# A change to a kernel

A Trainium2 kernel in Tile. Each change is traced through the code before it is run; then its result is given, and at the end why.

## The inputs

From the reference program:

~~~python
D_MODEL = 2048
BATCH = 1
SEQ = 256
DEPTH = 1
MIX_WIDTH = D_MODEL
ATTN_WIDTH = MIX_WIDTH // 2
LRU_WIDTH = MIX_WIDTH - ATTN_WIDTH
HEAD_DIM = 64
N_Q_HEADS = ATTN_WIDTH // HEAD_DIM
N_KV_HEADS = 4
Q_PER_KV = N_Q_HEADS // N_KV_HEADS
WINDOW = 128
BLOCK = 128
ROPE_THETA = 10000.0
LRU_BLOCK = 64
N_LRU_BLOCKS = LRU_WIDTH // LRU_BLOCK
CONV_WIDTH = 4
CONV_PAD_LEFT = 2
CONV_PAD_RIGHT = CONV_WIDTH - 1 - CONV_PAD_LEFT
LRU_C = 8.0
PEER_HEADS = 8
PEER_QDIM = 256
PEER_HALF = PEER_QDIM // 2
N_KEYS = 128
N_EXPERTS = N_KEYS * N_KEYS
PEER_TOPK = 16
PEER_CHUNK = 128
EPS = 1e-6
NEG = -1e30
Q_COLS = N_Q_HEADS * HEAD_DIM
KV_COLS = N_KV_HEADS * HEAD_DIM
IN_COLS = Q_COLS + 2 * KV_COLS + 2 * LRU_WIDTH
MLA_HEADS = 8
Q_LORA = 512
KV_LORA = 512
QK_NOPE = 128
QK_ROPE = 64
V_DIM = 128
Q_BLOCK = 128
DIL_HEADS = 8
DIL_DIM = 128
DIL_PATTERNS = ((128, 1), (512, 4), (2048, 16))
DIL_BLOCK = 64
N_BRANCH = 2
D_FF = -(-8 * D_MODEL // (3 * 256)) * 256
RMS_EPS = 1e-6
def setup_inputs(seed=0):
    out = dict(first_inputs(seed))
    for name, value in second_inputs(seed + 1).items():
        if name != "x":
            out[name + "_2"] = value
    return out
def setup_inputs(seed=0):
    import zlib
    import numpy as np
    out = dict(_drawn_inputs(seed))
    spreads = {}
    factors = {'sink': 8.0,
     'fwd_ba': 8.0,
     'fwd_bx': 8.0,
     'bwd_ba': 8.0,
     'bwd_bx': 8.0,
     'g_attn_out': 4.418,
     'g_lru_out': 5.018,
     'g_ffn': 8.0,
     'g_mix_2': 2.932,
     'b_gate_2': 8.0,
     'g_cq_2': 8.0,
     'g_ckv_2': 6.142,
     'g_q_nope_2': 8.0,
     'g_q_rope_2': 8.0,
     'g_k_nope_2': 8.0,
     'g_k_rope_2': 8.0,
     'g_q_dil_2': 8.0,
     'g_k_dil_2': 8.0,
     'g_ffn_2': 5.591}
    for name, (base, spread) in spreads.items():
        noise = np.random.default_rng([zlib.crc32(name.encode()), seed]).standard_normal(out[name].shape)
        drawn = base * np.exp(spread * noise) if base else spread * noise
        out[name] = __import__('jax').numpy.asarray(drawn.astype(out[name].dtype))
    for name, factor in factors.items():
        out[name] = (out[name] * factor).astype(out[name].dtype)
    return out
~~~

## The kernel

This version passes the check below. Parts that the changes do not touch are left out, as marked.

~~~python
from contextlib import ExitStack, contextmanager
import numpy as np
import concourse.bacc as bacc
import concourse.bass as bass
import concourse.tile as tile
from concourse import mybir
from concourse._compat import with_exitstack
from concourse.bass_utils import run_bass_kernel_spmd
# ... lines 9 to 14 stand in the diff
ALU = mybir.AluOpType
AX = mybir.AxisListType
P = 128
T = 256
D = 2048
EPS = 1e-6
WB = 4
NEG = -1e30
# ... lines 23 to 29 left out
for _n, _w in _VECS:
    VO[_n] = _o
    _o += _w
NV = _o
_ROWS = [("sink", 16), ("g_qr", 64), ("g_kr", 64), ("g_final", 2048), ("b_gate", 4096)]
RO = {}
_o = 0
for _n, _w in _ROWS:
# ... lines 38 to 43 stand in the diff
    V, S, G, TE = nc.vector, nc.scalar, nc.gpsimd, nc.tensor
    def pool(name, bufs=1, space=None, stack=ctx):
        kw = {"space": space} if space is not None else {}
        return stack.enter_context(tc.tile_pool(name=name, bufs=bufs, **kw))
    const = pool("const")
    wp = pool("wp")
    xp = pool("xp")
    pp = pool("pp", 8, bass.MemoryType.PSUM)
    dp = pool("dp", 1, bass.MemoryType.DRAM)
    sm = pool("sm", 2)
    def bank(name="bk"):
        tg, nb = {"lin": ("lin", 3), "tp": ("tp", 2), "sc": ("sc", 2), "z": ("sc", 2)}.get(name, ("x", 1))
        return pp.tile([P, 512], F32, tag=tg, name=name, bufs=nb)
    def small(shape, name, dt=F32, bufs=2):
        return sm.tile(shape, dt, tag=name, name=name, bufs=bufs)
# ... lines 59 to 61 left out
    ones = const.tile([P, 1], F32, tag="ones", name="ones")
    G.memset(ones, 1.0)
    vec = const.tile([P, NV], F32, tag="vec", name="vec")
    S.dma_start(vec, A["vecs"])
    rope = const.tile([P, 2, 2, 64], F32, tag="rope", name="rope")
    S.dma_start(rope, A["rope"])
    rows = const.tile([P, 144], F32, tag="rows", name="rows")
    S.dma_start(rows, A["rows"][0:144].partition_broadcast(P))
    sinkp = const.tile([P, 16], F32, tag="sinkp", name="sinkp")
    V.tensor_copy(sinkp.rearrange("p (g e j) -> p g e j", e=2, j=2),
                  rows[:, 0:16].rearrange("p (g j e) -> p g e j", e=2, j=2))
# ... lines 73 to 84 stand in the diff
            for c in range(0, 1024, step):
                r, q = raw[:, e * 1024 + c:e * 1024 + c + step], slice(c, c + step)
                S.activation(h[:, q], r, AF.Copy)
                V.tensor_sub(l[:, q], r, h[:, q].bitcast(F32))
# ... lines 89 to 94 stand in the diff
        TE.matmul(ps, lhsT=xl, rhs=wh, start=False, stop=stop)
    def linear(w, n, xt, kts, kbase=0, before=None):
        ps = [bank("lin"), bank("lin")]
        for kt in kts:
            if before is not None:
                before(kt)
            wh, wl = wtile(w[n, kt], 512 if before is not None and kt == kts[0] else 2048)
            for e, tt in ((0, 0), (0, 1), (1, 0), (1, 1)):
                for k in (2 * e, 2 * e + 1):
                    xh, xl = xt(4 * (kt - kbase) + k)
                    t = slice(tt * P, (tt + 1) * P)
                    mm3(ps[tt], xh[:, t], xl[:, t], wh[k], wl[k],
                        kt == kts[0] and k == 0, kt == kts[-1] and k == 3)
        return ps
    def split(ps, hi, lo, g):
        if g is None:
            S.activation(hi, ps, AF.Copy)
            V.tensor_tensor(lo, ps, hi.bitcast(F32), op=ALU.subtract)
        else:
            S.activation(hi, ps, AF.Copy, scale=g)
            V.scalar_tensor_tensor(lo, ps, g, hi.bitcast(F32), op0=ALU.mult, op1=ALU.subtract)
    def tsplit(src, st, j0, n, gcol):
        for j in range(j0, j0 + n, 2):
            ps = bank("tp")
            for jj in range(2):
                for tt in range(2):
                    TE.transpose(ps[:, jj * T + tt * P:jj * T + (tt + 1) * P], src(tt, j + jj), ident)
# ... lines 122 to 124 left out
    def rsqrt(dst, src, n, scale):
        v = small([P, n], f"rs_v{n}")
        i = small([P, n], f"rs_i{n}", I32)
        t = small([P, n], f"rs_t{n}")
        V.tensor_scalar(v, src, scale, EPS, op0=ALU.mult, op1=ALU.add)
        V.tensor_scalar(i, v.bitcast(I32), 1, None, op0=ALU.logical_shift_right)
        V.tensor_scalar(dst.bitcast(I32), i, -1, 0x5F3759DF, op0=ALU.mult, op1=ALU.add)
        for _ in range(3):
            V.tensor_tensor(t, dst, dst, op=ALU.mult)
            V.scalar_tensor_tensor(t, t, -0.5, v, op0=ALU.mult, op1=ALU.mult)
            V.scalar_tensor_tensor(dst, t, 1.5, dst, op0=ALU.add, op1=ALU.mult)
    def junk():
        return small([P, 512], "junk", mybir.dt.bfloat16, bufs=1)
    def sqt():
        return small([P, 512], "sqt", bufs=2)
    def chunk_sq(dst, n):
        for tt in range(2):
            S.activation(junk(), xs[:, tt, n * 512:(n + 1) * 512], AF.Square,
                         accum_out=dst[:, tt, n:n + 1])
    class St:
        def __init__(self, pl, n, name):
# ... lines 146 to 148 left out
            while k < n:
                m = min(8, n - k)
                if m == 8:
                    self.t.append((pl.tile([P, 8, T], F32R, tag="st", name=name + "h"),
                                   pl.tile([P, 8, T], F32R, tag="st", name=name + "l"), 0))
                else:
                    b = pl.tile([P, 8, T], F32R, tag="st", name=name)
                    self.t.append((b, b, 4))
# ... lines 157 to 163 left out
    def rope_apply(dst1, dst2, x, sc, tt, H):
# ... lines 165 to 178 left out
    b1, s1 = ExitStack(), ExitStack()
# ... lines 180 to 183 left out
    maskb = ap_.tile([P, 2, T], F32, tag="mask", name="mask", bufs=1)
# ... lines 185 to 189 left out
        for tt in range(2):
# ... lines 191 to 201 left out
    S.activation(ey, ab, AF.Exp, scale=-1.0)
    den = lp.tile([P, 16], F32, tag="sp_d", name="sp_d")
    V.tensor_scalar(den, ey, 2.0, None, op0=ALU.add)
    V.reciprocal(den, den)
    V.tensor_tensor(ey, ey, den, op=ALU.mult)
    V.tensor_tensor(den, ey, ey, op=ALU.mult)
# ... lines 208 to 210 left out
        V.tensor_tensor(ser, ser, den, op=ALU.mult)
        V.tensor_scalar(ser, ser, 1.0 / (2 * k + 1), None, op0=ALU.add)
    V.tensor_tensor(ser, ser, ey, op=ALU.mult)
    V.tensor_scalar(ab, lam, -1.0, 0.0, op0=ALU.mult, op1=ALU.max)
    spc = lp.tile([P, 16], F32, tag="spc", name="spc")
    V.scalar_tensor_tensor(spc, ser, 2.0, ab, op0=ALU.mult, op1=ALU.add)
# ... lines 217 to 221 left out
    def lru_half(c, ps):
        xr = [None, None]
        for tt in range(2):
# ... lines 225 to 245 left out
        for d in range(2):
            rt = lp.tile([P, 4, T], F32, tag="rt", name="rt")
# ... lines 248 to 276 left out
            af, uf = a.rearrange("p a t -> p (a t)"), it.rearrange("p a t -> p (a t)")
# ... lines 278 to 287 left out
        lru_half(c, linear(WIN, c, xt, range(4), before=load_x if c == 0 else None))
    yl = St(stp, 8, "yl")
    ssl = small([P, 2, 2], "ssl")
    for c in range(2):
        ps = linear(WIN, 2 + c, xt, range(4))
        xg = []
        for tt in range(2):
# ... lines 295 to 315 left out
        V.tensor_reduce(ssl[:, :, c], sst[:, 0:16].rearrange("p (a b) -> p a b", a=2)[:, :, 0:4],
                        axis=AX.X, op=ALU.add)
    ssl1 = small([P, 2], "ssl1")
    V.tensor_reduce(ssl1, ssl, axis=AX.X, op=ALU.add)
    rl = small([P, 2], "rl")
    rsqrt(rl, ssl1, 2, 1.0 / 1024)
    ps = linear(WIN, 4, xt, range(4))
# ... lines 323 to 325 left out
    for tt in range(2):
# ... lines 327 to 357 left out
    def attn1(c, f, tt, qT):
# ... lines 359 to 361 left out
        for e in range(2):
            ps = bank("sc")
            b = slice(e * 64, e * 64 + 64)
            for j in range(2):
                TE.matmul(ps[:, j * T:(j + 1) * T], lhsT=qT[b, 2 * f + j, tt * P:(tt + 1) * P],
                          rhs=kT[b, g, :], start=True, stop=True)
            V.tensor_tensor(s[:, 2 * e:2 * e + 2, :], ps.rearrange("p (a t) -> p a t", a=2),
                            maskb[:, tt, :].unsqueeze(1).to_broadcast([P, 2, T]), op=ALU.add)
        nm = small([P, 4], "nm1")
        V.tensor_reduce(nm, s, axis=AX.X, op=ALU.max)
        sk = sinkp[:, h0:h0 + 4]
        V.tensor_tensor(nm, nm, sk, op=ALU.max)
        V.tensor_scalar(nm, nm, -1.0, None, op0=ALU.mult)
        l = small([P, 4], "l1")
        for h in range(4):
            S.activation(s[:, h, :], s[:, h, :], AF.Exp, bias=nm[:, h:h + 1], accum_out=l[:, h:h + 1])
        e = small([P, 4], "e1")
        V.tensor_tensor(e, sk, nm, op=ALU.add)
        S.activation(e, e, AF.Exp)
        V.tensor_tensor(l, l, e, op=ALU.add)
        ob = bank("ob")
# ... lines 383 to 386 left out
        for j in range(2):
            xh, xl = ya(h0 // 2 + j)
            t = slice(tt * P, (tt + 1) * P)
            split(ob[:, j * P:(j + 1) * P], xh[:, t], xl[:, t], vcol("g_attn", h0 // 2 + j))
        for j in range(2):
            TE.matmul(ob[:, T:T + 1], lhsT=sq[:, j * P:(j + 1) * P], rhs=ones, start=j == 0, stop=j == 1)
        V.tensor_copy(ssa[:, tt, g:g + 1], ob[:, T:T + 1])
    for c in range(2):
        ps = linear(WIN, 5 + c, xt, range(4))
        qsb = []
        for tt in range(2):
# ... lines 398 to 400 left out
            qsb.append(q)
        qT = ap_.tile([P, 4, T], F32, tag="qT", name="qT", bufs=2)
        for j in range(0, 4, 2):
            tp = bank("tp")
            for jj in range(2):
                for tt in range(2):
                    TE.transpose(tp[:, jj * T + tt * P:jj * T + (tt + 1) * P],
                                 qsb[tt][:, 2 * (j + jj):2 * (j + jj) + 2, :].rearrange("p a d -> p (a d)"),
                                 ident)
            S.activation(qT[:, j:j + 2, :], tp.rearrange("p (a t) -> p a t", a=2), AF.Copy, scale=0.125)
# ... lines 411 to 413 left out
    ssa1 = small([P, 2], "ssa1")
    V.tensor_reduce(ssa1, ssa, axis=AX.X, op=ALU.add)
    ra = small([P, 2], "ra")
    rsqrt(ra, ssa1, 2, 1.0 / 1024)
    def resid(n, ps, r):
        for tt in range(2):
            x = xs[:, tt, n * 512:(n + 1) * 512]
            if r is None:
                V.tensor_tensor(x, ps[tt], x, op=ALU.add)
            else:
                V.scalar_tensor_tensor(x, ps[tt], r[:, tt:tt + 1], x, op0=ALU.mult, op1=ALU.add)
    for n in range(4):
        resid(n, linear(A["w_out"], n, yl, range(2, 4), 2), rl)
    ss1 = small([P, 2, 4], "ssx")
    x1t = St(stp, 16, "x1t")
    for n in range(4):
        resid(n, linear(A["w_out"], n, ya, range(0, 2)), ra)
        tsplit(lambda tt, j: xs[:, tt, j * P:(j + 1) * P], x1t, 4 * n, 4, lambda j: vcol("g_ffn", j))
        chunk_sq(ss1, n)
    ss1s = small([P, 2], "ss2")
    V.tensor_reduce(ss1s, ss1, axis=AX.X, op=ALU.add)
# ... lines 435 to 450 stand in the diff
    for n in range(4):
        ps = linear(A["w_pq"], n, x1t, range(4))
        qs = []
        for tt in range(2):
            q = rq.tile([P, 512], F32, tag="rq", name="rq", bufs=2)
            S.activation(q, ps[tt], AF.Copy, scale=r1[:, tt:tt + 1])
            qs.append(q)
        qT = rq.tile([P, 4, T], F32, tag="rqT", name="rqT", bufs=1)
        for j in range(0, 4, 2):
            tp = bank("tp")
            for jj in range(2):
                for tt in range(2):
                    TE.transpose(tp[:, jj * T + tt * P:jj * T + (tt + 1) * P],
                                 qs[tt][:, (j + jj) * P:(j + jj + 1) * P], ident)
            S.activation(qT[:, j:j + 2, :], tp.rearrange("p (a t) -> p a t", a=2), AF.Copy)
        for tt in range(2):
            ps = bank("sc")
            for j in range(4):
                TE.matmul(ps[:, j * P:(j + 1) * P], lhsT=qT[:, j, tt * P:(tt + 1) * P],
                          rhs=subk[:, 4 * n + j, :], start=True, stop=True)
            V.tensor_copy(ssb[tt][:, 4 * n:4 * n + 4, :], ps.rearrange("p (a k) -> p a k", a=4))
    r2p.close()
    low0 = tc.cur_priority
    low = [low0 + 200000]
    tc.cur_priority = low[0]
    @contextmanager
    def prompt():
        low[0] = tc.cur_priority
        tc.cur_priority = low0
# ... lines 480 to 524 stand in the diff
                                op=ALU.mult)
                V.tensor_reduce(kf[:, h, :], eq, axis=AX.X, op=ALU.add)
            dec.append(kf)
        ps = bank("sc")
        with prompt():
            for j, a in enumerate((g, dec[0], dec[1])):
                TE.transpose(ps[:, j * P:(j + 1) * P], a.rearrange("p a b -> p (a b)"), ident)
        t = slice(tt * P, (tt + 1) * P)
        V.tensor_copy(gT[:, t], ps[:, 0:P])
        V.tensor_copy(i1T[:, t], ps[:, P:2 * P])
# ... lines 535 to 550 stand in the diff
                    with prompt():
                        for m, g in enumerate((gTh, gT)):
                            S.activation(og[:, m, :], o1[:, k, :], AF.Copy, scale=g[:, t + k:t + k + 1])
                        TE.matmul(ps[:, (k - k0) * T:(k - k0 + 1) * T], lhsT=oh[:, k, :],
                                  rhs=og.rearrange("p a b -> p (a b)"), start=True, stop=True)
                pv = ps.rearrange("p (k m i) -> p m i k", k=2, m=2)
                gh = gp.tile([P, P, 2], F32, tag="gh", name="gh", bufs=2)
# ... lines 558 to 565 stand in the diff
        ps = linear(A["u"], n, x1t, range(4))
        act = []
        for tt in range(2):
            a = up.tile([P, 512], F32, tag="act", name="act", bufs=2)
            S.activation(a, ps[tt], AF.Gelu_apprx_tanh, scale=r1[:, tt:tt + 1])
            act.append(a)
        aT = up.tile([P, 4, T], F32, tag="actT", name="actT", bufs=2)
        for j in range(0, 4, 2):
            tp = bank("tp")
            for jj in range(2):
                for tt in range(2):
# ... lines 577 to 583 stand in the diff
    stp = pool("st2", 8, stack=s2)
    v1 = ExitStack()
    vp = pool("vph", 2, stack=v1)
    gfb = vp.tile([P, D], F32, tag="gfb", name="gfb", bufs=1)
    o = RO["g_final"][0]
    nc.sync.dma_start(gfb, A["rows"][o:o + D].partition_broadcast(P))
    acc = [[None] * 2 for _ in range(4)]
# ... lines 591 to 630 stand in the diff
    rf, rm, r12 = small([P, 2], "rf"), small([P, 2], "rm"), small([P, 2], "r12")
    for c in range(4):
        chunk_sq(ssp, c)
    V.tensor_reduce(sp1, ssp, axis=AX.X, op=ALU.add)
    rsqrt(rf, sp1, 2, 1.0 / D)
    for c in range(4):
        cs = slice(c * 512, (c + 1) * 512)
        for tt in range(2):
            V.scalar_tensor_tensor(xs[:, tt, cs], xs[:, tt, cs], rf[:, tt:tt + 1], gfb[:, cs],
                                   op0=ALU.mult, op1=ALU.mult)
        chunk_sq(ssq, c)
    V.tensor_reduce(sq1, ssq, axis=AX.X, op=ALU.add)
# ... lines 643 to 648 stand in the diff
    mq = pool("attn2", 1, stack=a2)
    mix[0] = mq
    SgD = dp.tile([2, 8, P, 512], F32, tag="sgd", name="sgd")
    W2 = A["w_in2"]
    def trans(src, n, dst, scale=1.0):
        for j in range(0, n, 2):
            m = min(2, n - j)
            tp = bank("tp")
            for jj in range(m):
                for tt in range(2):
                    TE.transpose(tp[:, jj * T + tt * P:jj * T + (tt + 1) * P], src(tt, j + jj), ident)
            S.activation(dst[:, j:j + m, :], tp[:, 0:m * T].rearrange("p (a t) -> p a t", t=T),
                         AF.Copy, scale=scale)
    def headnorm(ps, H, hd, r):
        n = H * hd
        ss = small([P, 2, H], f"hss{H}")
        for tt in range(2):
            sq = sqt()
            S.activation(sq[:, 0:n], ps[tt], AF.Square, scale=r[:, tt:tt + 1])
            V.tensor_reduce(ss[:, tt, :], sq[:, 0:n].rearrange("p (h d) -> p h d", d=hd), axis=AX.X, op=ALU.add)
        rn = small([P, 2, H], f"hrn{H}")
        rsqrt(rn.rearrange("p a b -> p (a b)"), ss.rearrange("p a b -> p (a b)"), 2 * H, 1.0 / hd)
        res = []
        for tt in range(2):
            y = mp.tile([P, 512], F32, tag="hn", name="hn", bufs=3)[:, 0:n].rearrange(
                "p (h d) -> p h d", d=hd)
            V.scalar_tensor_tensor(y, ps[tt].rearrange("p (h d) -> p h d", d=hd), r[:, tt:tt + 1],
                                   rn[:, tt, :].unsqueeze(2).to_broadcast([P, H, hd]),
                                   op0=ALU.mult, op1=ALU.mult)
            res.append(y)
        return res
    def heads4(ps, c, dst, r, g):
        y = headnorm(ps, 4, P, r)
        trans(lambda tt, j: y[tt][:, j, :], 4, dst[:, 4 * c:4 * c + 4, :], vcol(g))
    def attn_out(s, l, order, vv, st, h0, tt):
        ob = bank("ob")
        softmax_out(s, l, 4, lambda h, kk: vv[:, kk, (h0 + order[h]) * P:(h0 + order[h] + 1) * P],
                    lambda h: ob[:, order[h] * P:(order[h] + 1) * P])
        xh, xl = st.cols(h0, 4)
        t = slice(tt * P, (tt + 1) * P)
        split(ob.rearrange("p (h t) -> p h t", t=P), xh[:, :, t], xl[:, :, t], None)
    def gate(n):
        ps = linear(W2, 8 + n, y1t, range(4))
        bb = mp.tile([P, 512], F32, tag="bb", name="bb", bufs=1)
        o = RO["b_gate"][0] + n * 512
        nc.sync.dma_start(bb, A["rows"][o:o + 512].partition_broadcast(P))
        for tt in range(2):
            z = mp.tile([P, 512], F32, tag="z", name="z", bufs=2)
            V.scalar_tensor_tensor(z, ps[tt], r12[:, tt:tt + 1], bb, op0=ALU.mult, op1=ALU.add)
            S.activation(z, z, AF.Tanh, scale=0.5)
# ... lines 699 to 706 left out
    for c in range(2):
        ps = linear(W2, 4 + c, y1t, range(4))
        for tt in range(2):
            S.activation(vd[:, tt, c * 512:(c + 1) * 512], ps[tt], AF.Copy, scale=r12[:, tt:tt + 1])
    obt = St(stp, 8, "obt")
    for h0 in (0, 4):
        for tt in range(2):
            s = mq.tile([P, 4, T], F32, tag="s2", name="s2", bufs=2)
            for j in range(2):
                bias = mq.tile([P, 2, T], F32, tag="bias", name="bias", bufs=1)
                nc.sync.dma_start(bias, A["bias"][tt, :, h0 + 2 * j:h0 + 2 * j + 2, :])
                ps = bank("sc")
# ... lines 719 to 733 left out
        ps = linear(W2, n, y1t, range(4))
# ... lines 735 to 737 left out
        for tt in range(2):
# ... lines 739 to 760 left out
    for tt in range(2):
# ... lines 762 to 765 left out
    for tt in range(2):
# ... lines 767 to 780 left out
    for tt in range(2):
# ... lines 782 to 784 left out
    va = mq.tile([P, 2, 1024], F32, tag="v2", name="va")
    for c in range(2):
        ps = linear(A["w_ukv"], 2 + c, ckvt, range(1))
        for tt in range(2):
# ... lines 789 to 795 left out
        for tt in range(2):
# ... lines 797 to 820 left out
    for n in range(4):
        pb = linear(A["w_ob"], n, obt, range(2))
        yb = []
        for tt in range(2):
# ... lines 825 to 827 left out
            V.scalar_tensor_tensor(y.rearrange("p a b -> p (a b)"), g, 1.0, pb[tt], op0=ALU.add, op1=ALU.mult)
            yb.append(y)
        pa = linear(A["w_oa"], n, oat, range(2))
        for tt in range(2):
            g = mp.tile([P, 512], F32, tag="z", name="sg", bufs=2)
            nc.sync.dma_start(g, SgD[tt, n])
            V.scalar_tensor_tensor(g, g, 1.0, pa[tt], op0=ALU.add, op1=ALU.mult)
            y = yb[tt].rearrange("p a b -> p (a b)")
            V.tensor_tensor(y, y, g, op=ALU.add)
        tsplit(lambda tt, j: yb[tt][:, j % 4, :], yt, 4 * n, 4, lambda j: 0.5)
    ss3 = small([P, 2, 4], "ssx")
# ... lines 839 to 843 left out
    ss3s = small([P, 2], "ss2")
    V.tensor_reduce(ss3s, ss3, axis=AX.X, op=ALU.add)
    r3 = small([P, 2], "r3")
    rsqrt(r3, ss3s, 2, 1.0 / D)
    m2.close()
    f2 = ExitStack()
    fp = pool("ffn", 1, stack=f2)
    for lo_, hi_ in ((0, 6), (6, 11)):
        at = {}
        for i in range(lo_, hi_):
            pg = linear(A["w_gu"], i, x3t, range(4))
            sil = []
            for tt in range(2):
                z = fp.tile([P, 512], F32, tag="sil", name="sil", bufs=3)
                S.activation(z, pg[tt], AF.Silu, scale=r3[:, tt:tt + 1])
                sil.append(z)
# ... lines 860 to 862 left out
            a = fp.tile([P, 8, T], F32R, tag="at", name="at", bufs=6)
            for j in range(4):
                at[4 * i + j] = (a[:, j, :], a[:, 4 + j, :])
            for j in range(0, 4, 2):
                tp = bank("tp")
                for jj in range(2):
                    for tt in range(2):
                        TE.transpose(tp[:, jj * T + tt * P:jj * T + (tt + 1) * P],
                                     sil[tt][:, (j + jj) * P:(j + jj + 1) * P], ident)
                split(tp.rearrange("p (a t) -> p a t", a=2), a[:, j:j + 2, :], a[:, 4 + j:6 + j, :], None)
        for n in range(4):
            ps = linear(A["w_dn"], n, at.__getitem__, range(lo_, hi_))
            resid(n, ps, None)
            if hi_ == 11:
                for tt in range(2):
                    c = slice(n * 512, (n + 1) * 512)
                    nc.sync.dma_start(out[tt, :, c], xs[:, tt, c])
    f2.close()
    s2.close()
def _tiles(w):
    k, n = w.shape
    return np.ascontiguousarray(
        w.reshape(k // 512, 4, P, n // 512, 512).transpose(3, 0, 2, 1, 4)).reshape(
            n // 512, k // 512, P, 2048)
def _consts():
    inv = (10000.0 ** (-np.arange(32) / 32)).astype(np.float32)
    ang = np.arange(T, dtype=np.float32)[:, None] * inv[None, :]
    rope = np.stack([np.tile(np.cos(ang), 2), np.tile(np.sin(ang), 2)], axis=1).astype(np.float32)
    d = np.abs(np.arange(T)[:, None] - np.arange(T)[None, :])
    mask = np.where(d <= 128, 0.0, NEG).astype(np.float32)
    n = (d <= 64).astype(np.float64) + (d % 4 == 0) + (d % 16 == 0)
    slopes = 2.0 ** -np.arange(1, 9)
    with np.errstate(divide="ignore"):
        lc = np.where(n > 0, np.log(n), 0.0)
    bias = np.where(n[None] > 0, -slopes[:, None, None] * d[None] + lc[None], NEG).astype(np.float32)
# ... lines 898 to 904 stand in the diff
        return a.reshape(-1, P).T
    i = {k: np.asarray(v) for k, v in i.items()}
    i = {k: (v if k in ("x", "g_final") else v[0]) for k, v in i.items()}
    A = _consts()
    A["x"] = i["x"].reshape(2, P, D)
    w = i["w_in"]
    A["w_in"] = _tiles(np.concatenate([w[:, 2560:3584], w[:, 1536:2560], w[:, 1024:1536], w[:, :1024]], axis=1))
    A["w_out"] = _tiles(i["w_out"])
    A["gw"] = np.ascontiguousarray(np.stack(
        [i[n].reshape(8, 2, 64, 64).transpose(1, 2, 0, 3) for n in ("fwd_wa", "fwd_wx", "bwd_wa", "bwd_wx")],
        axis=2))
    v = {
        "g_mix": col(i["g_mix"]), "conv_w": col(i["conv_w"]), "conv_b": col(i["conv_b"]),
        "lru_b": np.concatenate([col(i[n]) for n in ("fwd_ba", "fwd_bx", "bwd_ba", "bwd_bx")], axis=1),
        "lam": np.concatenate([col(i["fwd_lam"]), col(i["bwd_lam"])], axis=1),
# ... lines 920 to 925 left out
    A["vecs"] = np.ascontiguousarray(np.concatenate([v[n] for n, _ in _VECS], axis=1))
    A["rows"] = np.concatenate([i["sink"], i["g_q_rope_2"], i["g_k_rope_2"], i["g_final"], i["b_gate_2"]])
    A["w_pq"] = _tiles(i["w_pq"])
    A["subk"] = np.ascontiguousarray(np.stack([i["sub_k1"], i["sub_k2"]], axis=1).transpose(3, 0, 1, 2)).reshape(P, 16, P)
    A["u"] = np.ascontiguousarray(
# ... lines 931 to 933 left out
    A["w_in2"] = _tiles(np.concatenate([w[:, 1088:4160], w[:, :1024], w[:, 4160:]], axis=1))
    w_kr = w[:, 1024:1088].reshape(16, P, 64).transpose(1, 0, 2)
    A["w_kr"] = np.ascontiguousarray(np.concatenate([w_kr, w_kr], axis=2)).reshape(P, 2048)
    w = i["w_uq_2"].reshape(512, 8, 192)
    A["w_uq"] = _tiles(np.concatenate([w[:, :, :128].reshape(512, 1024), w[:, :, 128:].reshape(512, 512)], axis=1))
    w = i["w_ukv_2"].reshape(512, 8, 256)
    A["w_ukv"] = _tiles(np.concatenate([w[:, :, :128].reshape(512, 1024), w[:, :, 128:].reshape(512, 1024)], axis=1))
    for n, s in (("w_oa", "w_o_mla_2"), ("w_ob", "w_o_dil_2"), ("w_o", "w_o_2"), ("w_gu", "w_gate_up_2"),
                 ("w_dn", "w_down_2")):
        A[n] = _tiles(i[s])
    return A
def kernel(**inputs):
    A = _layout(inputs)
    nc = bacc.Bacc("TRN2", target_bir_lowering=False, num_devices=1)
    aps, arr = {}, {}
    for n, a in A.items():
        a = np.ascontiguousarray(a)
        arr[f"in_{n}_dram"] = a
        aps[n] = nc.dram_tensor(f"in_{n}_dram", a.shape, mybir.dt.from_np(a.dtype), kind="ExternalInput").ap()
# ... lines 953 to 956 left out
    return np.asarray(r.results[0]["out_0_dram"]).reshape(1, T, D)
~~~

## The check

Each version is built for the chip and then run in the instruction-level simulator with its race detector on. The run must end, and the outputs must be finite and agree with the reference within bounds. A version can fail by a data race, a semaphore race, a deadlock, NaN or inf, wrong values, a read of memory that it has not written, or a refusal by the build. The simulator fills memory that was never written with NaN and refuses most reads of bytes that still belong to an earlier tile. Tile gives a tile its slot at its first write; tiles of one tag take their slots in the order in which the code first writes them, while other ready work may be reordered; a deadlock over slots is found when the kernel is built. The race detector takes semaphore waits and drains, with what follows from them, as order. Queue order serves between TensorE's matmuls and transposes, except in the row-tile case below; on another engine it does not order a compute instruction's write after an earlier compute instruction's read, whatever the distance. It also counts as data races, when nothing orders them, two engines on one PSUM bank and 32-partition quadrant, reads included; two matmuls from different row tiles of one tiling mode into one bank and quadrant; and two Pool instructions in which different Q7 cores both read or both write the same 16 partitions, the cores being counted from each operand's start partition. A wait on an engine's compute instruction covers its earlier compute instructions. Most reads of SBUF or PSUM bytes last written under another tensor's name are refused, padding included.

## Change 1, to the kernel above

~~~diff
--- before.py
+++ after.py
@@ -9,6 +9,7 @@
 from concourse.masks import make_identity
 F32 = mybir.dt.float32
 F32R = mybir.dt.float32r
+BF16 = mybir.dt.bfloat16
 I32 = mybir.dt.int32
 U32 = mybir.dt.uint32
 AF = mybir.ActivationFunctionType
@@ -38,6 +39,10 @@
     RO[_n] = (_o, _w)
     _o += _w
 NR = _o
+NA, NB, NC = 40, 31, 31
+CAPA, CAP0, CAP1 = NA * 128, (NA + NB) * 128, (NA + NB + NC) * 128
+NL = NA + NB + NC
+NOWHERE = 127 * 128
 @with_exitstack
 def tile_kernel(ctx: ExitStack, tc: tile.TileContext, A, out):
     nc = tc.nc
@@ -73,12 +78,16 @@
     def vcol(name, j=0):
         o = VO[name] + j
         return vec[:, o:o + 1]
-    def wtile(src, step=2048):
+    def wtile(src, step=2048, rows=None):
         raw = wp.tile([P, 2048], F32, tag="raw", name="raw", bufs=3)
-        for c in range(0, 2048, step):
-            nc.sync.dma_start(raw[:, c:c + step], src[:, c:c + step])
+        if rows is not None:
+            gather(raw, src, rows)
+        else:
+            for c in range(0, 2048, step):
+                nc.sync.dma_start(raw[:, c:c + step], src[:, c:c + step])
+        return halves(raw, min(step, 1024))
+    def halves(raw, step):
         hi, lo = [], []
-        step = min(step, 1024)
         for e in range(2):
             h = wp.tile([P, 1024], F32R, tag="whi", name="whi", bufs=WB)
             l = wp.tile([P, 1024], F32R, tag="wlo", name="wlo", bufs=WB)
@@ -89,6 +98,9 @@
             hi += [h[:, 0:512], h[:, 512:1024]]
             lo += [l[:, 0:512], l[:, 512:1024]]
         return hi, lo
+    def gather(dst, src, rows):
+        G.indirect_dma_start(out=dst, out_offset=None, in_=src,
+                             in_offset=bass.IndirectOffsetOnAxis(ap=rows, axis=0))
     def mm3(ps, xh, xl, wh, wl, start, stop):
         TE.matmul(ps, lhsT=xh, rhs=wh, start=start, stop=False)
         TE.matmul(ps, lhsT=xh, rhs=wl, start=False, stop=False)
@@ -435,16 +447,26 @@
     r1 = small([P, 2], "r1")
     rsqrt(r1, ss1s, 2, 1.0 / D)
     b1.close()
-    ActD = dp.tile([32, P, 1024], F32, tag="actd", name="actd")
-    GD = dp.tile([8, 32, P, P], F32, tag="gd", name="gd")
+    AG = dp.tile([129 * P, 512], F32, tag="ag", name="ag")
+    AGv = AG.rearrange("(i p) (e a t) -> p i e a t", p=P, e=2, a=2)
+    AG2 = AG.rearrange("r (e c) -> (r e) c", e=2)
+    lists = ExitStack()
+    xl_ = lists.enter_context(tc.tile_pool(name="lists", bufs=1, side="right"))
+    idv = xl_.tile([P, NL], U32, tag="idv", name="idv")
+    idg = xl_.tile([P, NL], U32, tag="idg", name="idg")
+    unc = xl_.tile([P, 2, P], F32, tag="unc", name="unc")
+    nunc = xl_.tile([P, 1], I32, tag="nunc", name="nunc")
     u1 = ExitStack()
     up = pool("uph", 2, stack=u1)
     r1p = ExitStack()
     rp = pool("route", 1, stack=r1p)
     r2p = ExitStack()
     iota = rp.tile([P, P], F32, tag="iota", name="iota")
+    gT, gTh, i1T, i2T = [rp.tile([P, T], F32, tag=n, name=n) for n in ("gT", "gTh", "i1T", "i2T")]
     nc.sync.dma_start(iota, A["iota"])
-    ssb = [rp.tile([P, 16, P], F32, tag=f"ssb{tt}", name="ssb") for tt in range(2)]
+    r4p = ExitStack()
+    rt = pool("rtmp", 1, stack=r4p)
+    ssb = [rt.tile([P, 16, P], F32, tag=f"ssb{tt}", name="ssb") for tt in range(2)]
     rq = pool("rq", 1, stack=r2p)
     subk = rq.tile([P, 16, P], F32, tag="subk", name="subk")
     nc.sync.dma_start(subk, A["subk"])
@@ -480,45 +502,42 @@
         yield
         tc.cur_priority = low[0]
     def top16(val, idx, src, w):
-        t = rp.tile([P, w], F32, tag=f"t16_{w}", name="t16", bufs=2)
+        t = rt.tile([P, w], F32, tag=f"t16_{w}", name="t16", bufs=2)
         V.max(val[:, 0:8], src)
         V.max_index(idx[:, 0:8], val[:, 0:8], src)
         V.match_replace(t, val[:, 0:8], src, -3.0e38)
         V.max(val[:, 8:16], t)
         V.max_index(idx[:, 8:16], val[:, 8:16], t)
-    r3p = ExitStack()
-    gp = pool("gates", 1, stack=r3p)
-    gT, gTh, i1T, i2T = [rp.tile([P, T], F32, tag=n, name=n) for n in ("gT", "gTh", "i1T", "i2T")]
     for tt in range(2):
-        v16 = rp.tile([P, 16, 16], F32, tag="v16", name="v16")
-        x16 = rp.tile([P, 16, 16], U32, tag="x16", name="x16")
+        v16 = rt.tile([P, 16, 16], F32, tag="v16", name="v16")
+        x16 = rt.tile([P, 16, 16], U32, tag="x16", name="x16")
         for hh in range(16):
             top16(v16[:, hh, :], x16[:, hh, :], ssb[tt][:, hh, :], P)
-        xf = rp.tile([P, 16, 16], F32, tag="xf", name="xf")
+        xf = rt.tile([P, 16, 16], F32, tag="xf", name="xf")
         V.tensor_copy(xf, x16)
-        sc = rp.tile([P, 8, 16], F32, tag="rsc", name="rsc")
-        sel = rp.tile([P, 8, 16], U32, tag="sel", name="sel")
+        sc = rt.tile([P, 8, 16], F32, tag="rsc", name="rsc")
+        sel = rt.tile([P, 8, 16], U32, tag="sel", name="sel")
         for h in range(8):
-            cand = rp.tile([P, 16, 16], F32, tag="cand", name="cand", bufs=2)
+            cand = rt.tile([P, 16, 16], F32, tag="cand", name="cand", bufs=2)
             V.tensor_tensor(cand, v16[:, 2 * h, :].unsqueeze(2).to_broadcast([P, 16, 16]),
                             v16[:, 2 * h + 1, :].unsqueeze(1).to_broadcast([P, 16, 16]), op=ALU.add)
             top16(sc[:, h, :], sel[:, h, :], cand.rearrange("p a b -> p (a b)"), 256)
-        g = rp.tile([P, 8, 16], F32, tag="gate", name="gate")
+        g = rt.tile([P, 8, 16], F32, tag="gate", name="gate")
         V.tensor_tensor(g, sc, sc[:, :, 0:1].to_broadcast([P, 8, 16]), op=ALU.subtract)
         S.activation(g, g, AF.Exp)
-        gs = rp.tile([P, 8], F32, tag="gsum", name="gsum")
+        gs = rt.tile([P, 8], F32, tag="gsum", name="gsum")
         V.tensor_reduce(gs, g, axis=AX.X, op=ALU.add)
         V.reciprocal(gs, gs)
         V.tensor_tensor(g, g, gs.unsqueeze(2).to_broadcast([P, 8, 16]), op=ALU.mult)
         dec = []
         for half, op, c in ((0, ALU.logical_shift_right, 4), (1, ALU.bitwise_and, 15)):
-            ai = rp.tile([P, 8, 16], U32, tag="seli", name="seli", bufs=2)
+            ai = rt.tile([P, 8, 16], U32, tag="seli", name="seli", bufs=2)
             V.tensor_scalar(ai, sel, c, None, op0=op)
-            af = rp.tile([P, 8, 16], F32, tag="self", name="self", bufs=2)
+            af = rt.tile([P, 8, 16], F32, tag="self", name="self", bufs=2)
             V.tensor_copy(af, ai)
-            kf = rp.tile([P, 8, 16], F32, tag=f"kf{half}", name="kf")
+            kf = rt.tile([P, 8, 16], F32, tag=f"kf{half}", name="kf")
             for h in range(8):
-                eq = rp.tile([P, 16, 16], F32, tag="eq", name="eq", bufs=2)
+                eq = rt.tile([P, 16, 16], F32, tag="eq", name="eq", bufs=2)
                 V.tensor_tensor(eq, af[:, h, :].unsqueeze(2).to_broadcast([P, 16, 16]),
                                 iota[:, 0:16].unsqueeze(1).to_broadcast([P, 16, 16]), op=ALU.is_equal)
                 V.tensor_tensor(eq, eq, xf[:, 2 * h + half, :].unsqueeze(1).to_broadcast([P, 16, 16]),
@@ -535,16 +554,23 @@
         V.tensor_copy(i2T[:, t], ps[:, 2 * P:3 * P])
         V.tensor_copy(gTh[:, t].bitcast(F32R), gT[:, t])
         V.tensor_tensor(gT[:, t], gT[:, t], gTh[:, t], op=ALU.subtract)
+    r4p.close()
+    r3p = ExitStack()
+    gp = pool("gates", 1, stack=r3p)
+    used = rp.tile([P, 2, P], F32, tag="used", name="used")
+    zr = gp.tile([P, 8, P], F32, tag="oh1", name="zr", bufs=2)
+    G.memset(zr[:, 0:4], 0.0)
+    S.dma_start(AG[0:P, :], zr[:, 0:4].rearrange("p a b -> p (a b)"))
     for c in range(8):
-        gsb = gp.tile([P, P, 32], F32, tag="gsb", name="gsb", bufs=1)
-        for t0 in range(0, 32, 4):
+        gsb = gp.tile([P, P, 32], F32, tag="gsb", name="gsb", bufs=2)
+        for t0 in range(0, 32, 8):
             t = 32 * c + t0
-            io = iota.unsqueeze(1).to_broadcast([P, 4, P])
-            oh = gp.tile([P, 4, P], F32R, tag="oh2", name="oh2", bufs=2)
-            V.tensor_tensor(oh, io, i2T[:, t:t + 4].unsqueeze(2).to_broadcast([P, 4, P]), op=ALU.is_equal)
-            o1 = gp.tile([P, 4, P], F32, tag="oh1", name="oh1", bufs=2)
-            V.tensor_tensor(o1, io, i1T[:, t:t + 4].unsqueeze(2).to_broadcast([P, 4, P]), op=ALU.is_equal)
-            for k0 in range(0, 4, 2):
+            io = iota.unsqueeze(1).to_broadcast([P, 8, P])
+            oh = gp.tile([P, 8, P], F32R, tag="oh2", name="oh2", bufs=2)
+            V.tensor_tensor(oh, io, i2T[:, t:t + 8].unsqueeze(2).to_broadcast([P, 8, P]), op=ALU.is_equal)
+            o1 = gp.tile([P, 8, P], F32, tag="oh1", name="oh1", bufs=2)
+            V.tensor_tensor(o1, io, i1T[:, t:t + 8].unsqueeze(2).to_broadcast([P, 8, P]), op=ALU.is_equal)
+            for k0 in range(0, 8, 2):
                 ps = bank("sc")
                 for k in range(k0, k0 + 2):
                     og = gp.tile([P, 2, P], F32R, tag="og", name="og", bufs=3)
@@ -558,8 +584,116 @@
                 with prompt():
                     S.activation(gh, pv[:, 0], AF.Copy)
                     V.tensor_tensor(gsb[:, :, t0 + k0:t0 + k0 + 2], gh, pv[:, 1], op=ALU.add)
-        S.dma_start(GD[c].rearrange("g p f -> p g f"), gsb.rearrange("p (g i) t -> p g (i t)", i=4))
+        t0 = c % 4 * 32
+        S.dma_start(AGv[:, 1:129, c // 4, 1, t0:t0 + 32], gsb)
+        if t0 == 0:
+            V.tensor_reduce(used[:, c // 4, :], gsb, axis=AX.X, op=ALU.max)
+        else:
+            um = gp.tile([P, P], F32, tag="um", name="um")
+            V.tensor_reduce(um, gsb, axis=AX.X, op=ALU.max)
+            V.tensor_tensor(used[:, c // 4, :], used[:, c // 4, :], um, op=ALU.max)
     r3p.close()
+    kp = pool("places", 1, stack=r1p)
+    tri = kp.tile([P, 2, P], F32, tag="tri", name="tri")
+    nc.sync.dma_start(tri, A["tri"])
+    trib = kp.tile([P, 2, P], BF16, tag="trib", name="trib")
+    V.tensor_copy(trib, tri)
+    iota1 = kp.tile([P, P], F32, tag="iota1", name="iota1")
+    V.tensor_scalar(iota1, iota, 1.0, None, op0=ALU.add)
+    pidx = kp.tile([P, 1], F32, tag="pidx", name="pidx")
+    nc.sync.dma_start(pidx, A["pidx"])
+    def kt_(name, n=1, dt=F32, bufs=1):
+        return kp.tile([P, n, P], dt, tag=name, name=name, bufs=bufs)
+    def ranks(m, n, tot):
+        mb = kt_(f"mb{n}", n, BF16)
+        V.tensor_copy(mb, m)
+        ps = bank("sc")
+        with prompt():
+            for e in range(2):
+                TE.matmul(ps[:, e * n * P:(e + 1) * n * P], lhsT=trib[:, e, :],
+                          rhs=mb.rearrange("p n k -> p (n k)"), start=True, stop=True)
+        pv = ps[:, 0:2 * n * P].rearrange("p (e n k) -> p e n k", e=2, n=n)
+        r = kt_(f"rk{n}", n)
+        for i in range(n):
+            cs = kt_("colsum")[:, 0, :]
+            V.tensor_copy(cs, pv[:, 1, i])
+            V.tensor_tensor_scan(tot[:, i, :], tri[:, 1, :], cs, 0.0, op0=ALU.mult, op1=ALU.add)
+            V.tensor_tensor(r[:, i, :], tot[:, i, :], cs, op=ALU.subtract)
+        V.tensor_tensor(r, r, pv[:, 0], op=ALU.add)
+        return r
+    V.tensor_scalar(used, used, 0.0, None, op0=ALU.is_gt)
+    inA, totA = kt_("ina"), kt_("tota")
+    V.tensor_tensor(inA[:, 0, :], used[:, 0, :], used[:, 1, :], op=ALU.mult)
+    rA = ranks(inA, 1, totA)
+    V.scalar_tensor_tensor(inA, rA, float(CAPA), inA, op0=ALU.is_lt, op1=ALU.mult)
+    nA = kp.tile([P, 1], F32, tag="na", name="na")
+    V.tensor_scalar(nA, totA[:, 0, P - 1:P], float(CAPA), None, op0=ALU.min)
+    rest, totR = kt_("rest", 2), kt_("totr", 2)
+    V.tensor_tensor(rest, used, inA.to_broadcast([P, 2, P]), op=ALU.subtract)
+    rR = ranks(rest, 2, totR)
+    place = kt_("place", 2)
+    V.scalar_tensor_tensor(place[:, 0, :], rR[:, 0, :], nA[:, 0:1], rest[:, 0, :], op0=ALU.add, op1=ALU.mult)
+    V.tensor_tensor(rA, rA, inA, op=ALU.mult)
+    V.tensor_tensor(place[:, 0, :], place[:, 0, :], rA[:, 0, :], op=ALU.add)
+    V.scalar_tensor_tensor(place[:, 0, :], place[:, 0, :], float(NOWHERE), used[:, 0, :],
+                           op0=ALU.subtract, op1=ALU.mult)
+    V.scalar_tensor_tensor(place[:, 1, :], rR[:, 1, :], float(CAP0 - NOWHERE), rest[:, 1, :],
+                           op0=ALU.add, op1=ALU.mult)
+    V.tensor_scalar(place, place, float(NOWHERE), None, op0=ALU.add)
+    for tt, (m, cap) in enumerate(((used, CAP0), (rest, CAP1))):
+        V.scalar_tensor_tensor(unc[:, tt, :], place[:, tt, :], float(cap), m[:, tt, :],
+                               op0=ALU.is_ge, op1=ALU.mult)
+    us = kp.tile([P, 1], F32, tag="us", name="us")
+    V.tensor_reduce(us, unc.rearrange("p a b -> p (a b)"), axis=AX.X, op=ALU.add)
+    usb = kp.tile([P, 1], BF16, tag="usb", name="usb")
+    V.tensor_copy(usb, us)
+    ps = bank("sc")
+    with prompt():
+        TE.matmul(ps[:, 0:1], lhsT=trib[:, 1, :], rhs=usb, start=True, stop=True)
+    V.tensor_scalar(nunc, ps[:, 0:1], 16384.0, None, op0=ALU.min)
+    pli = kt_("pli", 2, I32)
+    V.tensor_copy(pli, place)
+    lane, blk = kt_("lane", 2), kt_("blk", 2)
+    for dst, op, c in ((lane, ALU.bitwise_and, 127), (blk, ALU.logical_shift_right, 7)):
+        ti = kt_("ti", 2, I32)
+        V.tensor_scalar(ti, pli, c, None, op0=op)
+        V.tensor_copy(dst, ti)
+    N0 = NA + NB
+    o0 = bank("x")[:, 0:2 * N0].rearrange("p (m b) -> p m b", m=2)
+    o1 = bank("sc")[:, 0:2 * (NL - N0)].rearrange("p (m b) -> p m b", m=2)
+    J = 8
+    def bc(x, j, n):
+        return x[:, j:j + J].unsqueeze(2).to_broadcast([P, J, n])
+    for j in range(0, P, J):
+        ln = []
+        for tt in range(2):
+            l = kp.tile([P, J, P], BF16, tag="ln", name="ln", bufs=3)
+            V.tensor_tensor(l, iota.unsqueeze(1).to_broadcast([P, J, P]), bc(lane[:, tt, :], j, P),
+                            op=ALU.is_equal)
+            ln.append(l)
+        b1 = kp.tile([P, J, NL], BF16, tag="b1", name="b1", bufs=2)
+        for tt, (a, b) in enumerate(((0, N0), (N0, NL))):
+            V.tensor_tensor(b1[:, :, a:b], iota[:, a:b].unsqueeze(1).to_broadcast([P, J, b - a]),
+                            bc(blk[:, tt, :], j, b - a), op=ALU.is_equal)
+        bb = kp.tile([P, 2, J, NL], BF16, tag="bb2", name="bb2", bufs=2)
+        with prompt():
+            S.activation(bb[:, 0], b1, AF.Copy, scale=pidx[:, 0:1])
+        V.tensor_tensor(bb[:, 1], b1, bc(iota1, j, NL), op=ALU.mult)
+        with prompt():
+            for i in range(J):
+                f = dict(start=j + i == 0, stop=j + i == P - 1)
+                TE.matmul(o0, lhsT=ln[0][:, i, :], rhs=bb[:, :, i, 0:N0], **f)
+                TE.matmul(o1, lhsT=ln[1][:, i, :], rhs=bb[:, :, i, N0:NL], **f)
+    ids = kp.tile([P, 2, NL], F32, tag="ids", name="ids")
+    V.tensor_copy(ids[:, :, 0:N0], o0)
+    V.tensor_copy(ids[:, :, N0:NL], o1)
+    idf = kp.tile([P, NL], F32, tag="idf", name="idf")
+    V.scalar_tensor_tensor(idf, ids[:, 1, :], 128.0, ids[:, 0, :], op0=ALU.mult, op1=ALU.add)
+    V.tensor_scalar(ids[:, 0, :], idf, -128.0, 0.0, op0=ALU.add, op1=ALU.max)
+    V.tensor_copy(idv, ids[:, 0, :])
+    V.tensor_scalar(idf[:, NA:], idf[:, NA:], 2.0, None, op0=ALU.mult)
+    V.tensor_scalar(idf[:, N0:], idf[:, N0:], 1.0, None, op0=ALU.add)
+    V.tensor_copy(idg, idf)
     r1p.close()
     tc.cur_priority = low0
     for n in range(32):
@@ -577,7 +711,8 @@
                     TE.transpose(tp[:, jj * T + tt * P:jj * T + (tt + 1) * P],
                                  act[tt][:, (j + jj) * P:(j + jj + 1) * P], ident)
             S.activation(aT[:, j:j + 2, :], tp.rearrange("p (a t) -> p a t", a=2), AF.Copy)
-        S.dma_start(ActD[n], aT.rearrange("p a t -> p (a t)"))
+        for tt in range(2):
+            S.dma_start(AGv[:, 4 * n + 1:4 * n + 5, tt, 0, :], aT[:, :, tt * P:(tt + 1) * P])
     u1.close()
     s1.close()
     s2 = ExitStack()
@@ -591,40 +726,91 @@
     for c, tags in enumerate((("tp", "tp"), ("sc", "sc"), ("lin", "lin"), ("lin", "x"))):
         for tt in range(2):
             acc[c][tt] = bank(tags[tt])
-    def vblock(b, hh, hl, vh, vl, cs):
+    VE = A["v"].rearrange("b p d -> (b p) d")
+    RA = list(range(NA))
+    RB = sorted(range(NA, NL), key=lambda b: (b - NA) % NB * 2 + (b >= NA + NB))
+    order = sorted([((i + 0.5) / (NA - 2), b) for i, b in enumerate(RA[:-2])] +
+                   [((i + 0.5) / len(RB), b) for i, b in enumerate(RB)])
+    order = [b for _, b in order] + RA[-2:]
+    def tiles_of(b):
+        return (0, 1) if b < NA else (0,) if b < NA + NB else (1,)
+    def gated(ag, n):
+        h = vp.tile([P, 4, P], F32, tag="vh", name="vh", bufs=1)[:, 0:n]
+        av = ag[:, 0:n * 256].rearrange("p (n a t) -> p n a t", a=2, t=P)
+        V.tensor_tensor(h, av[:, :, 0], av[:, :, 1], op=ALU.mult)
+        hh = vp.tile([P, 4, P], F32R, tag="vhh", name="vhh", bufs=4)[:, 0:n]
+        S.activation(hh, h, AF.Copy)
+        hl = vp.tile([P, 4, P], F32R, tag="vhl", name="vhl", bufs=4)[:, 0:n]
+        V.tensor_tensor(hl, h, hh.bitcast(F32), op=ALU.subtract)
+        return hh, hl
+    got = {}
+    def prepare(b):
+        if b in got:
+            return
+        ag = vp.tile([P, 1024], F32, tag="vag", name="vag", bufs=3)
+        if b < NA:
+            bs = list(range(b, min(b + 2, NA)))
+            for i, x in enumerate(bs):
+                gather(ag[:, i * 512:(i + 1) * 512], AG, idg[:, x:x + 1])
+            hh, hl = gated(ag, 2 * len(bs))
+            for i, x in enumerate(bs):
+                got[x] = [(hh[:, 2 * i + tt], hl[:, 2 * i + tt]) for tt in range(2)]
+        else:
+            end = NA + NB if b < NA + NB else NL
+            bs = list(range(b, min(b + 4, end)))
+            for i, x in enumerate(bs):
+                gather(ag[:, i * 256:(i + 1) * 256], AG2, idg[:, x:x + 1])
+            hh, hl = gated(ag, len(bs))
+            for i, x in enumerate(bs):
+                got[x] = [(hh[:, i], hl[:, i])] * 2
+    fresh = [True, True]
+    def vblock(b, vh, vl, cs, stop=False):
         for c in cs:
+            for tt in tiles_of(b):
+                hh, hl = got[b][tt]
+                mm3(acc[c][tt], hh, hl, vh[c], vl[c], fresh[tt], stop)
+        for tt in tiles_of(b):
+            fresh[tt] = False
+    last = []
+    for i, b in enumerate(order):
+        prepare(b)
+        if i + 1 < len(order):
+            prepare(order[i + 1])
+        if i >= len(order) - 2:
+            break
+        vh, vl = wtile(VE, rows=idv[:, b:b + 1])
+        vblock(b, vh, vl, range(4))
+    for b in order[-2:]:
+        last.append((b, *wtile(VE, rows=idv[:, b:b + 1])))
+    more = nc.values_load(nunc[0:1, 0:1], min_val=0, max_val=16384)
+    with tc.If(more > 0):
+        with tc.For_i(0, P, 1) as k:
+            ag = vp.tile([P, 1024], F32, tag="vag", name="vag", bufs=3)
+            nc.sync.dma_start(ag[:, 0:512], AG[bass.ds(k * P + P, P), :])
+            gv = ag[:, 0:512].rearrange("p (e a t) -> p e a t", e=2, a=2)
+            u2 = small([P, 2], "u2")
+            V.tensor_copy(u2, unc[:, :, bass.ds(k, 1)].rearrange("p a b -> p (a b)"))
             for tt in range(2):
-                t = slice(tt * P, (tt + 1) * P)
-                mm3(acc[c][tt], hh[:, t], hl[:, t], vh[c], vl[c], b == 0, b == P - 1)
-    last = []
-    for gidx in range(32):
-        aT = vp.tile([P, 4, T], F32, tag="va", name="va")
-        nc.sync.dma_start(aT.rearrange("p a t -> p (a t)"), ActD[gidx])
-        gt = vp.tile([P, 8, 4, 32], F32, tag="vg", name="vg")
-        nc.sync.dma_start(gt.rearrange("p c i t -> p c (i t)"), GD[:, gidx].rearrange("c p f -> p c f"))
-        h = vp.tile([P, 4, T], F32, tag="vh", name="vh", bufs=1)
-        for i in range(4):
-            V.tensor_tensor(h[:, i, :].rearrange("p (c t) -> p c t", t=32),
-                            aT[:, i, :].rearrange("p (c t) -> p c t", t=32), gt[:, :, i, :], op=ALU.mult)
-        hh = vp.tile([P, 4, T], F32R, tag="vhh", name="vhh")
-        S.activation(hh, h, AF.Copy)
-        hl = vp.tile([P, 4, T], F32R, tag="vhl", name="vhl")
-        V.tensor_tensor(hl, h, hh.bitcast(F32), op=ALU.subtract)
-        for i in range(4):
-            b = 4 * gidx + i
-            vh, vl = wtile(A["v"][b])
-            if b < P - 2:
-                vblock(b, hh[:, i, :], hl[:, i, :], vh, vl, range(4))
-            else:
-                last.append((b, hh[:, i, :], hl[:, i, :], vh, vl))
+                V.tensor_scalar(gv[:, tt, 1, :], gv[:, tt, 1, :], u2[:, tt:tt + 1], None, op0=ALU.mult)
+            hh, hl = gated(ag, 2)
+            raw = wp.tile([P, 2048], F32, tag="raw", name="raw", bufs=3)
+            nc.sync.dma_start(raw, VE[bass.ds(k * P, P), :])
+            for c in range(4):
+                r = raw[:, c * 512:(c + 1) * 512]
+                vh = vp.tile([P, 512], F32R, tag="fh", name="fh", bufs=1)
+                S.activation(vh, r, AF.Copy)
+                vl = vp.tile([P, 512], F32R, tag="fl", name="fl", bufs=1)
+                V.tensor_sub(vl, r, vh.bitcast(F32))
+                for tt in range(2):
+                    mm3(acc[c][tt], hh[:, tt], hl[:, tt], vh, vl, False, False)
     gfm = small([P, 16], "gfm", bufs=1)
     V.tensor_tensor(gfm, vec[:, VO["g_final"]:VO["g_final"] + 16], vec[:, VO["g_mix_2"]:VO["g_mix_2"] + 16],
                     op=ALU.mult)
     ssp, ssq = small([P, 2, 4], "ssx"), small([P, 2, 4], "ssx")
     y1t = St(stp, 16, "y1t")
     for c in range(4):
-        for a in last:
-            vblock(*a, (c,))
+        for i, (b, vh, vl) in enumerate(last):
+            vblock(b, vh, vl, (c,), i == 1)
         resid(c, acc[c], None)
         tsplit(lambda tt, j: xs[:, tt, j * P:(j + 1) * P], y1t, 4 * c, 4, lambda j: gfm[:, j:j + 1])
     sp1, sq1 = small([P, 2], "ss2"), small([P, 2], "ssq1")
@@ -643,6 +829,7 @@
     rsqrt(rm, sq1, 2, 1.0 / D)
     V.tensor_tensor(r12, rf, rm, op=ALU.mult)
     v1.close()
+    lists.close()
     m2 = ExitStack()
     mp = pool("mix2", 1, stack=m2)
     a2 = ExitStack()
@@ -898,7 +1085,9 @@
     def tok(a):
         return np.ascontiguousarray(a.reshape((2, P) + a.shape[1:]).swapaxes(0, 1))
     iota = np.broadcast_to(np.arange(P, dtype=np.float32), (P, P)).copy()
-    return {"rope": tok(rope), "mask": tok(mask), "iota": iota,
+    tri = np.stack([np.triu(np.ones((P, P), np.float32), 1), np.ones((P, P), np.float32)], axis=1)
+    pidx = np.arange(P, dtype=np.float32)[:, None].copy()
+    return {"tri": tri, "pidx": pidx, "rope": tok(rope), "mask": tok(mask), "iota": iota,
             "bias": np.ascontiguousarray(bias.reshape(8, 2, P, T).transpose(1, 2, 0, 3))}
 def _layout(i):
     def col(a):
~~~

### Trace

1. Hunks in order.
 - Constants: NA=40, NB=NC=31, NL=102, CAPA=5120, CAP0=9088, CAP1=13056, NOWHERE=16256.
 - `wtile` gains `rows`, and its tail becomes `halves`; `gather` is an indirect DMA issued from Pool.
 - DRAM tiles `ActD` and `GD` become `AG` [16512,512], with views `AGv` and `AG2`; pool `lists` holds idv, idg, unc, nunc.
 - Routing temporaries move from `rp` to `rt`, which is closed before `gates`.
 - The gates loop takes 8 tokens at a time, gsb gets two slots, and a `used` reduction is added.
 - Pool `places` computes ranks, places and index lists, using banks "sc" and "x".
 - Activations are stored into `AG`.
 - The value loop runs over 102 gathered blocks, followed by a conditional fallback loop.
 - The host adds tri and pidx; `lists.close()` follows `v1.close()`.

2. Pool nesting. Opening order is up, rp, rt, rq; r2p closes rq, then r4p closes rt, then gp opens and closes, then kp opens on r1p. That is last in, first out. `top16` uses `rt`, and all its calls precede `r4p.close()`. gT, gTh, i1T, i2T and `used` stay in rp, which lives until `r1p.close()`.

3. Space, gates phase. Before, rp held about 35 KiB (ssb 16, gT group 4, iota 0.5, temporaries 14.5) and gp 29 KiB, so 64 KiB. Now rp holds 5.5, gp 53.5 (gsb 32, oh1 8, oh2 8, og 3, gh 2, um 0.5) and lists 1.9, about 61 KiB. The rt phase with rq is about 53 KiB, and `places` is about 30 KiB.
 Value phase, in bytes. Before: 8192 + va 8192 + vg 8192 + vh 4096 + vhh 8192 + vhl 8192 = 45056. Now: 8192 + vag 12288 + vh 2048 + vhh 8192 + vhl 8192 + fh 2048 + fl 2048 = 43008, plus lists 416+416+1024+32 = 1888, plus u2 64, giving 44960. That is below the old total.

4. Is every byte of `AG` written before a gather? Rows 0..127 come from `zr[:, 0:4]`, which the memset fills. Gates: `AGv[:, 1:129, c // 4, 1, t0:t0 + 32]`; c=0 gives token tile 0, t 0..31, c=3 gives 96..127, c=7 gives tile 1, 96..127. Activations: n=0 writes i 1..4, n=15 writes 61..64, n=31 writes 125..128, for both tt. All of it is covered under the one name AG. The gather names the whole source, so Tile's access tracking makes it wait for those DMAs. The Trainium skill's DMA page says that only completion semaphores order such DMAs; Tile emits them.

5. Ranks. `tri[:,0]` is strictly upper, so as lhsT it counts partitions k<m; `tri[:,1]` is ones, giving column sums. The scan is state*1 + colsum, minus colsum, an exclusive prefix. For n=2 the PSUM output is 2*256=512 columns, exactly one bank. The second start clears bits only, and nothing accumulates there. 0/1 operands are exact in bf16, and so are `us` up to 256, iota1 up to 128 and pidx up to 127.

6. Places. Tile 0: shared experts get rA<5120, others nA+rR0, unused 16256. Tile 1's rest gets 9088+rR1, others 16256. 16256 has lane 0 and blk 127, and the lists compare only 0..70 and 71..101, so it matches nothing. Overflow in tile 0, for example place 9088, has blk 71, outside 0..70, and `unc` marks it by is_ge CAP0. Tile 1 is alike with CAP1. A shared expert beyond CAPA stays in `rest` for both tiles. No expert is lost or counted twice.

7. Lists. o0 is [P,2,71] in bank "x", o1 is [P,2,31] in an "sc" bank. Their groups start at j+i=0 and stop at 127 in different banks, so neither start clears the other's bits. Result idf = 128*(i1+1)+i2, or 0 when empty. idv = max(idf-128, 0), at most 16383. idg doubles from column 40 and adds 1 from 71; the maximum is 2*16511+1=33023, below 33024. Empty places read zero rows of AG and value row 0: product 0, finite.

8. Does `gated` match the layout? An A row of 512 is (e a t), so n index 2*i+tt; a B row of 256 is (a t). Both agree with `got`.

9. Could the four vhh/vhl slots deadlock? RB alternates 40, 71, 41, 72. A tile-0 B group is live over 6/62=0.097 of the order. In that time its tile-1 partner starts and at most two A pairs do, since pairs start 2/38=0.0526 apart and three would need 0.105. The fourth later group therefore begins after the last use. The one-block-ahead prepare waits at most on the block emitted next, which does not need the new group. An A pair's span is shorter. The final pair (38,39) stays held while the fallback takes the slot of a finished group. vag is consumed at once by its multiply.

10. whi/wlo: the two retained blocks take 2 slots each of 4. The fallback uses fh and fl, not whi or wlo, so it does not block.

11. Accumulation. First block is 40 (0.5/62=0.0081 against A's 0.0132), tile 0, start for c 0..3; then fresh[0] is False. Block 0 starts tile 1 and accumulates in tile 0. A middle block continues both or one. Blocks 38 and 39 cover both tiles, and i==1 gives stop to both. Each acc has its own bank.

12. Fallback. `nunc` is the sum on every partition, clamped to 16384, matching the load bounds. For k=0 rows 128..255 of AG pair with VE rows 0..127; for k=127, rows 16384..16511 with 16256..16383. Gates are multiplied by `unc[:, :, k]`, partition i2. Is `unc[:, :, bass.ds(k, 1)].rearrange("p a b -> p (a b)")` buildable? The merged dim has b of size 1 and a stepping 128, describable as one step; whether the builder accepts that merge is not printed. It is the least certain build point, with the loop inside an If.

13. Engine legality. Gathers touch DRAM and SBUF only, on Pool. The PSUM reads by Vector take one PSUM input each: `V.tensor_tensor(r, r, pv[:, 0])`, and colsum is copied out first. Scan inputs both start at partition 0. Pool memset and gathers start at partition 0, so each core keeps its own partitions.

14. Weighing. Index arithmetic, coverage, slot order and space all close. The riskiest new access is the indexed read of AG, closed by the complete row writes in step 4 and the whole-tensor source. The remaining doubt is builder acceptance of the dynamic SBUF view and the nested control flow. A pass is expected.

Verdict before the run: it passes the check (chance of passing: 75 in 100).

### Result

The version passed the check. It also gave the right result on a Trainium2 chip.

## Why change 1 passed

A near version deadlocked:

~~~text
DeadlockException: Deadlock detected!
Tile whi_14835 (needed by I-14808, BassTileConditionalBlock from kernel.py::787) is waiting for a slot of tag 'whi' (without tag= or offset=, a tile's tag is its name) of pool 'wp' (bufs=4); all of that tag's slots are held by whi_14774, whi_14778, whi_14786, whi_14790.
If the tiles on a line above must be live at the same time, raise bufs= for their tag or give some of them another tag.
  line 1140, in kernel: with tile.TileContext(nc, schedule_with_timeline_sim=True) as tc:
~~~

From that version to this one:

~~~diff
--- before.py
+++ after.py
@@ -618,5 +618,5 @@
             cs = kt_("colsum")[:, 0, :]
             V.tensor_copy(cs, pv[:, 1, i])
-            V.tensor_tensor_scan(tot[:, i, :], iota1, cs, 0.0, op0=ALU.bypass, op1=ALU.add)
+            V.tensor_tensor_scan(tot[:, i, :], tri[:, 1, :], cs, 0.0, op0=ALU.mult, op1=ALU.add)
             V.tensor_tensor(r[:, i, :], tot[:, i, :], cs, op=ALU.subtract)
         V.tensor_tensor(r, r, pv[:, 0], op=ALU.add)
@@ -660,7 +660,6 @@
         V.tensor_copy(dst, ti)
     N0 = NA + NB
-    ps = bank("x")
-    o0 = ps[:, 0:2 * N0].rearrange("p (m b) -> p m b", m=2)
-    o1 = ps[:, 2 * N0:2 * NL].rearrange("p (m b) -> p m b", m=2)
+    o0 = bank("x")[:, 0:2 * N0].rearrange("p (m b) -> p m b", m=2)
+    o1 = bank("sc")[:, 0:2 * (NL - N0)].rearrange("p (m b) -> p m b", m=2)
     J = 8
     def bc(x, j, n):
@@ -797,8 +796,12 @@
             raw = wp.tile([P, 2048], F32, tag="raw", name="raw", bufs=3)
             nc.sync.dma_start(raw, VE[bass.ds(k * P, P), :])
-            vh, vl = halves(raw, 1024)
             for c in range(4):
+                r = raw[:, c * 512:(c + 1) * 512]
+                vh = vp.tile([P, 512], F32R, tag="fh", name="fh", bufs=1)
+                S.activation(vh, r, AF.Copy)
+                vl = vp.tile([P, 512], F32R, tag="fl", name="fl", bufs=1)
+                V.tensor_sub(vl, r, vh.bitcast(F32))
                 for tt in range(2):
-                    mm3(acc[c][tt], hh[:, tt], hl[:, tt], vh[c], vl[c], False, False)
+                    mm3(acc[c][tt], hh[:, tt], hl[:, tt], vh, vl, False, False)
     gfm = small([P, 16], "gfm", bufs=1)
     V.tensor_tensor(gfm, vec[:, VO["g_final"]:VO["g_final"] + 16], vec[:, VO["g_mix_2"]:VO["g_mix_2"] + 16],
~~~

The easiest place to break is the slot order around the `tc.If`. Before it, `for b in order[-2:]` runs `wtile` for blocks 38 and 39. Each call fills two `whi` and two `wlo` tiles, so with `WB = 4` all four slots of both tags are taken. Their reader, `vblock(b, vh, vl, (c,), i == 1)`, stands after the conditional block.

The near version called `halves(raw, 1024)` inside that block, which asks for more `whi`. Its message says so: `whi_14835`, needed by the BassTileConditionalBlock I-14808, waits while four `whi` tiles hold every slot. Tiles of one tag are first written in code order, so these are the last four before the block: the two of block 38 and the two of block 39. The block could not start before a slot came free, and no slot came free before the matmuls behind it. Per the Tile rules, an `If` is scheduled as one unit.

This version writes `tag="fh"` and `tag="fl"` from `vp`, which nothing outside the loop holds. `vhh` and `vhl` have four slots, and only the pair (38, 39) must outlive the block.

The near version also put `o0` and `o1` in one bank. By the Trainium skill's PSUM page, the second start there would clear the first group's bits. That effect was not run; here the banks are "x" and "sc".

The trace in hindsight. Step 10 decided it: two retained blocks take two `whi` slots each, 2 × 2 = 4 = `WB`, and the fallback asks for `fh` and `fl` instead. The near version's message confirms that count. Step 9 closes the same question for `vhh` and `vhl`, and step 7 gives the separate banks. Recounted, step 3's 43008 + 1888 + 64 = 44960 bytes and step 7's 33023 below 33024 hold. The result settles step 12's doubt: the builder accepts the `bass.ds(k, 1)` view and the loop inside the If. Whether the inputs made `more > 0` is not printed, so the fallback's values may not have been exercised.

To carry over. When a conditional block is added between the writes of retained tiles and last reads that depend on the block, count for each tag of which the block writes a new tile how many slots those retained tiles hold: if they hold all of them, the build deadlocks.
